# A change to a kernel

A Trainium2 kernel in raw Bass. Each change is traced through the code before it is run; then its result is given, and at the end why.

## The inputs

From the reference program:

~~~python
D_MODEL = 1024
BATCH = 1
SEQ = 128
DEPTH = 1
DEC_BATCH = 1
DEC_SEQ = 1024
PAST_LEN = 128
GRID_W = 64
NH = 4
DK = 128
DV = 256
D_A = NH * DV
CHUNK = 64
POOL_WINDOWS = (2, 4, 8, 16)
POOL_GROUP = 128
D_POOL = POOL_GROUP * len(POOL_WINDOWS)
D_FF = 2816
CONV_W = 3
EPS = 1e-6
IN_SIZES = (NH * DK, NH * DK, D_A, D_A, 2 * NH, 2 * NH, D_POOL, D_MODEL, D_MODEL)
IN_COLS = int(sum(IN_SIZES))
IN_SPLIT_POINTS = [int(s) for s in np.cumsum(IN_SIZES)[:-1]]
kernel_name = 'bidir_mlstm_pool_hybrid_diffusion_step'
_drawn_inputs = setup_inputs
def setup_inputs(seed: int = 0) -> dict:
    key = jax.random.key(seed)
    ks = jax.random.split(key, 32)
    nrm = lambda kk, shape, s: jax.random.normal(kk, shape, jnp.float32) * s
    gain = lambda kk, shape: 1.0 + 0.05 * jax.random.normal(kk, shape, jnp.float32)
    b_i = -1.0 + 0.1 * jax.random.normal(ks[10], (DEPTH, 2 * NH), jnp.float32)
    b_f = jnp.linspace(3.0, 6.0, 2 * NH, dtype=jnp.float32)[None, :] + 0.1 * jax.random.normal(ks[11], (DEPTH, 2 * NH), jnp.float32)
    return {
        'x_prompt': nrm(ks[0], (BATCH, SEQ, D_MODEL), 1.0),
        'x_sample': nrm(ks[1], (DEC_BATCH, DEC_SEQ, D_MODEL), 1.0),
        'state_C': nrm(ks[2], (DEC_BATCH, DEPTH, 2, NH, DK, DV), DK ** -0.5),
        'state_n': nrm(ks[3], (DEC_BATCH, DEPTH, 2, NH, DK), DK ** -0.5),
        'state_m': nrm(ks[4], (DEC_BATCH, DEPTH, 2, NH), 0.5),
        'c': nrm(ks[5], (DEC_BATCH, D_MODEL), 1.0),
        'c_ctx': nrm(ks[6], (D_MODEL,), 1.0),
        'w_ada': nrm(ks[7], (DEPTH, D_MODEL, 6 * D_MODEL), 0.5 * D_MODEL ** -0.5),
        'b_ada': nrm(ks[8], (DEPTH, 6 * D_MODEL), 0.02),
        'g_pre_mix': gain(ks[9], (DEPTH, D_MODEL)),
        'g_post_mix': gain(ks[12], (DEPTH, D_MODEL)),
        'g_pre_ffn': gain(ks[13], (DEPTH, D_MODEL)),
        'g_post_ffn': gain(ks[14], (DEPTH, D_MODEL)),
        'w_in': nrm(ks[15], (DEPTH, D_MODEL, IN_COLS), D_MODEL ** -0.5),
        'b_gates': jnp.concatenate([b_i, b_f], axis=-1),
        'g_head': gain(ks[16], (DEPTH, NH, DV)),
        'w_pool': nrm(ks[17], (DEPTH, len(POOL_WINDOWS), POOL_GROUP, POOL_GROUP), POOL_GROUP ** -0.5),
        'pool_scale': 1.0 + 0.1 * jax.random.normal(ks[18], (DEPTH, D_POOL), jnp.float32),
        'w_br_a': nrm(ks[19], (DEPTH, D_A, D_MODEL), D_A ** -0.5),
        'w_br_b': nrm(ks[20], (DEPTH, D_POOL, D_MODEL), D_POOL ** -0.5),
        'w_out': nrm(ks[21], (DEPTH, D_MODEL, D_MODEL), D_MODEL ** -0.5),
        'w_up': nrm(ks[22], (DEPTH, D_MODEL, 2 * D_FF), D_MODEL ** -0.5),
        'conv_w': nrm(ks[23], (DEPTH, CONV_W, 2 * D_FF), CONV_W ** -0.5),
        'conv_b': nrm(ks[24], (DEPTH, 2 * D_FF), 0.02),
        'w_down': nrm(ks[25], (DEPTH, D_FF, D_MODEL), D_FF ** -0.5),
    }
def setup_inputs(seed=0):
    import zlib
    import numpy as np
    out = dict(_drawn_inputs(seed))
    spreads = {}
    factors = {'state_C': 8.0,
     'state_n': 8.0,
     'state_m': 8.0,
     'g_post_mix': 3.6,
     'g_pre_ffn': 2.813,
     'g_post_ffn': 3.944,
     'g_head': 6.949,
     'conv_b': 7.567,
     'pool_scale': 2.842}
    for name, (base, spread) in spreads.items():
        noise = np.random.default_rng([zlib.crc32(name.encode()), seed]).standard_normal(out[name].shape)
        drawn = base * np.exp(spread * noise) if base else spread * noise
        out[name] = __import__('jax').numpy.asarray(drawn.astype(out[name].dtype))
    for name, factor in factors.items():
        out[name] = (out[name] * factor).astype(out[name].dtype)
    return out
~~~

## The kernel

This version passes the check below. Parts that the changes do not touch are left out, as marked.

~~~python
import numpy as np
import concourse.bass as bass
from concourse import mybir
F32 = mybir.dt.float32
F32R = mybir.dt.float32r
BF16 = mybir.dt.bfloat16
ALU = mybir.AluOpType
ACT = mybir.ActivationFunctionType
P = 128
DM = 1024
KD = DM // P
CTX = 128
LAT = 1024
T = CTX + LAT
NT = T // P
NB = 3
BW = T // NB
TB = BW // P
NH = 4
DK = 128
DV = 256
VW = DV + 1
# ... lines 23 to 32 left out
GR = 36
V_BADA, V_GPM, V_GQM, V_GPF, V_GQF, V_GH, V_PS, V_C = 0, 48, 56, 64, 72, 80, 88, 92
V_W0, V_W1, V_W2, V_CB = 108, 152, 196, 240
NV = 284
H_ID, H_SEL, H_MASK, H_POOL = 0, 128, 128 + 8 * 128, 128 + 10 * 128
# ... lines 38 to 74 left out
    return mains, seg_start
def build(nc, x_prompt, x_sample, state_C, state_n, state_m, c, c_ctx, w_ada, b_ada, g_pre_mix, g_post_mix,
          g_pre_ffn, g_post_ffn, w_in, b_gates, g_head, w_pool, pool_scale, w_br_a, w_br_b, w_out, w_up,
# ... lines 78 to 87 stand in the diff
    for s in range(1, NM):
        raw_items.append(("unit", s))
        if s <= 48 - ADA0:
# ... lines 91 to 98 left out
    use_of = {}
# ... lines 100 to 117 left out
    Q_P1 = 3 * len(uses)
    U_YA = len(uses)
# ... lines 120 to 128 left out
    base = [(nc.sbuf_base + 63) // 64 * 64]
    def place(name, shape, dt=F32, at=None):
        size = int(np.prod(shape[1:])) * (2 if dt == BF16 else 4)
        off = base[0] if at is None else at
        if at is None:
            base[0] += (size + 31) // 32 * 32
        return nc.alloc_sbuf_tensor_at(name, shape, dt, offset=off)
    ident = place("ident", [P, P])
    vT = place("vT", [P, NV])
# ... lines 138 to 143 left out
    stat = place("stat", [P, 4, NT])
# ... lines 145 to 147 left out
    H_hi = place("H_hi", [P, KD, T], F32R)
    H_lo = place("H_lo", [P, KD, T], F32R)
    ring_hi = place("ring_hi", [P, RS, 1024], F32R)
# ... lines 151 to 169 stand in the diff
    Wt = place("Wt", [P, 2, P])
    Et = place("Et", [P, 2, P])
    Pt = place("Pt", [P, 2, P])
    kw = place("kw", [P, 2, P])
    qs = place("qs", [P, 2, P])
    sel = place("sel", [P, 8, P], F32R)
    idbf = place("idbf", [P, P], BF16)
# ... lines 177 to 209 stand in the diff
    x1_dram = nc.dram_tensor("z_x1", (NT, P, DM), F32, kind="Internal").ap()
    S = lambda name: nc.alloc_semaphore(name)
    s_cst, s_vec, s_x, s_wg, s_st0 = S("s_cst"), S("s_vec"), S("s_x"), S("s_wg"), S("s_st0")
    landed = [S(f"landed{i}") for i in range(RS)]
    hi_ready, lo_ready, ada_used = S("hi_ready"), S("lo_ready"), S("ada_used")
    done0, evac0 = S("done0"), S("evac0")
    done1, evac1 = S("done1"), S("evac1")
    done2, evac2 = S("done2"), S("evac2")
    act_seq, dve_seq, pool_seq = S("act_seq"), S("dve_seq"), S("pool_seq")
    vec_done, cond_done, ada0_done, coef1 = S("vec_done"), S("cond_done"), S("ada0_done"), S("coef1")
    ss_done, rt_done, x_scaled = S("ss_done"), S("rt_done"), S("x_scaled")
    t_done, tl_done = S("t_done"), S("tl_done")
    g_lf, g_ready, g_pe, g_tok = S("g_lf"), S("g_ready"), S("g_pe"), S("g_tok")
    ones_done = S("ones_done")
    attB = S("attB")
    attA, attX, attP, attN, attC = S("attA"), S("attX"), S("attP"), S("attN"), S("attC")
# ... lines 226 to 232 stand in the diff
    coef2, gtb_pe, gtb_done = S("coef2"), S("gtb_pe"), S("gtb_done")
    x_in = [S("x_in0"), S("x_in1")]
    x1_ready, x1_stored = S("x1_ready"), [S("x1s0"), S("x1s1")]
# ... lines 236 to 242 stand in the diff
    s_outn = [S("s_outA"), S("s_outB")]
    def tile_cols(w, kt, c0):
        return w.rearrange("(k p) c -> p k c", p=P)[:, 0:kt, c0:c0 + P]
    cols_of = {"q": CQ, "k": CK, "v": CV, "o": CO, "u": CU, "ga": CGA, "gb": CGB}
    def unit_source(s):
# ... lines 248 to 259 stand in the diff
    def row_parts(b):
        return [(0, 1, CTX), (CTX, (BW - CTX) // ROW, ROW)] if b == 0 else [(0, BW // ROW, ROW)]
    def put_out(eng, t):
        eng.wait_ge(fin_o, t + 1)
        dst = y_prompt[0] if t == 0 else y_sample[0, (t - 1) * P:t * P, :]
        eng.dma_start(dst, acc[:, t, :]).then_inc(s_outn[t % 2], 16)
# ... lines 266 to 276 left out
    stage_no = {it: w for w, it in enumerate(stage_order())}
    def n_stage():
        return len(stage_no)
    NORM_AFTER = (4, 7, 8)
    def gate_rows(pe, coef, g0):
        pe.wait_ge(coef2, 1)
        for cond in range(2):
            if g0 + cond:
                pe.wait_ge(gtb_done, g0 + cond)
            for k in range(KD):
                mm = pe.matmul(ps[:, 6 + k // 4, (k % 4) * P:(k % 4 + 1) * P],
# ... lines 288 to 291 left out
    def evac_q(act, q0, dst, scale, exps, done, evac, ps_):
        for b in range(NB):
            act.wait_ge(done, q0 + b + 1)
            kw_ = {} if scale is None else {"scale": scale}
            act.activation(dst[:, b * BW:(b + 1) * BW], ps_[:, b, 0:BW], ACT.Copy, **kw_).then_inc(evac, 1)
            if b == 0:
                exps()
    def free_slot(eng, s):
        p = s - RS
        if p < 0:
# ... lines 302 to 317 stand in the diff
            for v in vecA:
                n = v.shape[0] // P
                sp.dma_start(vecs[at:at + n, 0, :], v.rearrange("(r p) -> r p", p=P)).then_inc(s_vec, 16)
                at += n
            for j, o, v in ((1, 0, conv_w[0, 0]), (1, 44, conv_w[0, 1]), (2, 0, conv_w[0, 2]), (2, 44, conv_b[0])):
                sp.dma_start(vecs[o:o + 44, j, :], v.rearrange("(r p) -> r p", p=P)).then_inc(s_vec, 16)
            sp.dma_start(X0[:, 0, :], x_prompt[0]).then_inc(s_x, 16)
            sp.dma_start(X0[:, 1:NT, :], x_sample[0].rearrange("(t p) d -> p t d", p=P)).then_inc(s_x, 16)
            for n, it in enumerate(raw_items):
# ... lines 327 to 332 left out
                if it[0] == "ada":
                    src, kt = tile_cols(w_ada[0], KD, it[1] * P), KD
                else:
                    src, kt = unit_source(it[1])
# ... lines 337 to 368 left out
        def _(pool):
# ... lines 370 to 376 left out
            for d in range(2):
                pool.dma_start(gbias[32 * d:32 * d + 4, 0:1], bg[4 * d:4 * d + 4, :]).then_inc(s_wg, 16)
                pool.dma_start(gbias[32 * d:32 * d + 4, 1:2], bg[8 + 4 * d:12 + 4 * d, :]).then_inc(s_wg, 16)
                pool.dma_start(m0t[32 * d:32 * d + 4, :], state_m[0, 0, d].rearrange("(r c) -> r c", c=1)).then_inc(s_wg, 16)
            pool.dma_start(wgate[:, :, :], w_in[0].rearrange("(k p) c -> p k c", p=P)[:, :, CG:CG + 16]).then_inc(s_wg, 16)
            pool.dma_start(poolM[:, :, :], consts[:, H_POOL:H_POOL + 8 * P].rearrange("p (m c) -> p m c", c=P)).then_inc(s_wg, 16)
# ... lines 383 to 390 stand in the diff
                for d in range(2):
                    pool.dma_start(Cst[:, d, 0:DV], state_C[0, 0, d, h]).then_inc(c_in, 16)
                    pool.dma_start(Cst[:, d, DV:VW], state_n[0, 0, d, h].rearrange("(r c) -> r c", c=1)).then_inc(c_in, 16)
                pool.wait_ge(attC, 18 * h + 2)
# ... lines 395 to 416 stand in the diff
                src = x_prompt[0] if t == 0 else x_sample[0, (t - 1) * P:t * P, :]
                pool.dma_start(xld[:, t % 2, :], src).then_inc(x_in[t % 2], 16)
                if t >= 1:
                    pool.wait_ge(x1_ready, t)
                    pool.dma_start(x1_dram[t - 1], X1[:, t - 1, :]).then_inc(x1_stored[(t - 1) % 2], 16)
            pool.wait_ge(x1_ready, NT)
            pool.dma_start(x1_dram[NT - 1], X1[:, NT - 1, :]).then_inc(x1_stored[(NT - 1) % 2], 16)
# ... lines 424 to 436 stand in the diff
                if q >= 3:
                    pe.wait_ge(evac0, q - 2)
            def mm3(out, whi, wlo, xhi, xlo, first, last):
# ... lines 440 to 442 left out
            def block_product(out, s, b, kt, xhi, xlo, pieces=None):
                r = s % RS
                for k in range(kt):
                    w = slice(k * P, (k + 1) * P)
                    tok = slice(b * BW, (b + 1) * BW)
                    mm = mm3(out, ring_hi[:, r, w], ring_lo[:, r, w], xhi[:, k, tok], xlo[:, k, tok], k == 0, k == kt - 1)
# ... lines 449 to 521 left out
            def hm_turn(h):
                pe.wait_ge(hscaled, h + 1)
                for j in range(2):
                    turn(None, lambda o, t, j=j: pe.transpose(o, hm[h % 2][:, t, j * P:(j + 1) * P], ident[:, :]),
                         3 * use_of[("hm", 2 * h + j)])
            for m, (kind, idx) in enumerate(mains):
# ... lines 528 to 558 left out
                if m and mains[m - 1][0] == "v":
                    vi = mains[m - 1][1]
                    pe.wait_ge(evac0, 3 * use_of[("main", m - 1)] + 3)
                    turn(None, lambda o, t: pe.transpose(o, sc[vi % 2][:, t * P:(t + 1) * P], ident[:, :]),
                         3 * use_of[("turn", vi)])
# ... lines 564 to 591 stand in the diff
                                 k == 0, k == KD - 1)
                    mm.then_inc(done0, 1)
            for d in range(KD):
                s = S_OUT + d
                pe.wait_ge(lo_ready, s + 1)
                for b in range(NB):
# ... lines 598 to 600 left out
                    for k in range(KD):
# ... lines 602 to 605 left out
                        mm = mm3(ps[:, b, 0:BW], ring_hi[:, r, w], ring_lo[:, r, w], H_hi[:, k, tok], H_lo[:, k, tok],
# ... lines 607 to 667 left out
        def _(act):
            seq = [0]
            def link(ins):
                seq[0] += 1
                ins.then_inc(act_seq, 1)
                act.wait_ge(act_seq, seq[0])
            def hi_split(s):
                if s >= S_FF:
                    return ff_hi(s - S_FF, None)
                n = raw_n(s)
                w = unit_width(s)
                act.wait_ge(landed[n % RS], 16 * (n // RS + 1))
                free_slot(act, s)
                act.activation(ring_hi[:, s % RS, 0:w], raw[:, n % RS, 0:w], ACT.Copy).then_inc(hi_ready, 1)
# ... lines 682 to 741 left out
            def evac_copy(q0, dst, scale=None, func=ACT.Copy):
                for b in range(NB):
                    act.wait_ge(done0, q0 + b + 1)
                    out = dst(b)
                    src = ps[:, b, 0:BW]
                    if len(out.shape) == 3:
                        src = src.rearrange("p (t s) -> p t s", s=P)
                    kw_ = {} if scale is None else {"scale": scale}
                    act.activation(out, src, func, **kw_).then_inc(evac0, 1)
            def hm_evac(h):
                for j in range(2):
                    item = ("hm", 2 * h + j)
                    st = stage_slot(item)
                    q0 = 3 * use_of[item]
                    evac_copy(q0, lambda b: stage[st][:, b * BW:(b + 1) * BW])
                    put(item, q0 + 3)
            def hm_norm(h):
                act.wait_ge(attN, 18 * (h + 1))
# ... lines 760 to 766 stand in the diff
            hi_split(1)
            for m, (kind, idx) in enumerate(mains):
                seg = m - SEG
# ... lines 770 to 773 left out
                if 1 <= m <= 48 - ADA0:
                    j = ADA0 + m - 1
                    act.wait_ge(ada_used, j + 1)
                    act.wait_ge(done0, q0 + 1)
                    act.activation(modT[:, j, :], ps[:, 0, 400:402], ACT.Identity, bias=vT[:, V_BADA + j:V_BADA + j + 1])
                if kind == "gates":
                    act.wait_ge(s_wg, 16 * 9)
# ... lines 781 to 792 stand in the diff
                    def exps():
                        h, i = seg // 9, seg % 9
                        e = h * 9 + i
# ... lines 796 to 822 left out
                if m and mains[m - 1][0] == "v":
                    vi = mains[m - 1][1]
                    q1 = 3 * use_of[("turn", vi)]
                    if vi == 0:
                        act.wait_ge(s_out, 32)
                    evac_copy(q1, lambda b: vaug[(vi // 2) % 2][:, b * TB:(b + 1) * TB, (vi % 2) * P:(vi % 2 + 1) * P])
                if m == 2:
                    act.wait_ge(g_pe, 1)
                    for src, dst, f, sc_ in ((3, a_tok, ACT.Copy, 1.0), (4, en_tok, ACT.Exp, -1.0)):
                        for d in range(2):
# ... lines 833 to 866 stand in the diff
                evac_copy(3 * (U_OUT + d), lambda b: yT[:, d, b * BW:(b + 1) * BW])
                if d == 0:
                    for cond in range(2):
                        act.wait_ge(gtb_pe, cond + 1)
                        act.activation(gtb1[:, cond, :], ps[:, 6:8, :].rearrange("p a b -> p (a b)"), ACT.Copy).then_inc(gtb_done, 1)
# ... lines 872 to 930 left out
        def _(dve):
            seq = [0]
            def link(ins):
                seq[0] += 1
                ins.then_inc(dve_seq, 1)
                dve.wait_ge(dve_seq, seq[0])
            def sub_hi(out, full, hi):
                return dve.tensor_tensor(out, full, hi.bitcast(F32), ALU.subtract)
            def lo_split(s):
                if s >= S_FF:
                    return ff_lo(s - S_FF, None)
                n, w = raw_n(s), unit_width(s)
                dve.wait_ge(hi_ready, s)
                sub_hi(ring_lo[:, s % RS, 0:w], raw[:, n % RS, 0:w], ring_hi[:, s % RS, 0:w]).then_inc(lo_ready, 1)
            def ff_lo(j, i):
                n0, r = N_FF + j, (S_FF + j) % RS
                dve.wait_ge(hi_ready, lin(S_FF + j, 12, i))
                sub_hi(ring_lo[:, r, :], raw[:, n0 % RS, :], ring_hi[:, r, :]).then_inc(lo_ready, 1)
            def rows(col, n):
# ... lines 950 to 956 stand in the diff
            dve.wait_ge(s_wg, 16 * 9)
            dve.memset(ring_hi[:, 0, :].bitcast(F32), 0.0)
            link(dve.memset(ring_lo[:, 0, :].bitcast(F32), 0.0))
# ... lines 960 to 974 left out
            def norm_lo(q0, n0, tile, b):
                for k in range(KD):
                    w = n0 + b * KD + k
                    dve.wait_ge(evac0, q0 + b * KD + k + 1)
                    tok = slice(b * BW, (b + 1) * BW)
                    sub_hi(H_lo[:, k, tok], tile[:, w % 2, :], H_hi[:, k, tok]).then_inc(tl_done, 1)
# ... lines 981 to 1002 stand in the diff
                dve.tensor_copy(mprev[bwd, 1:NT - 1], m3[bwd, 2:NT, 0])
                dve.tensor_tensor(aa, li, bb, ALU.subtract)
                link(dve.tensor_tensor(gg, bb, mm_, ALU.subtract))
                link(dve.tensor_tensor(yy.rearrange("p (t s) -> p t s", s=P), gg.rearrange("p (t s) -> p t s", s=P),
# ... lines 1007 to 1050 left out
            for m, (kind, idx) in enumerate(mains):
# ... lines 1052 to 1055 left out
                if m == SEG - 4:
                    dve.wait_ge(g_tok, 1)
                    dve.wait_ge(s_out, 32)
                    dve.memset(vaug[0][:, :, DV:VW], 1.0)
                    dve.memset(vaug[1][:, :, DV:VW], 1.0).then_inc(ones_done, 1)
                if seg >= 0:
                    h, i = seg // 9, seg % 9
# ... lines 1063 to 1068 stand in the diff
                        dve.wait_ge(hrt, 2 * h + 2)
                        link(dve.reciprocal(hstat[:, 0, :], hstat[:, 1, :]))
# ... lines 1071 to 1111 stand in the diff
                    dve.wait_ge(mixhi, b * KD + k + 1)
                    sub_hi(H_lo[:, k, tok], mixF[:, k, tok], H_hi[:, k, tok]).then_inc(mix_ready, 1)
            for d in range(KD):
# ... lines 1115 to 1119 left out
            for t in range(NT):
# ... lines 1121 to 1137 left out
                    scale_tile(t - 2)
                if t == NT - 1:
                    scale_tile(t - 1)
# ... lines 1141 to 1147 stand in the diff
                    ins.then_inc(dve_ff, 1)
                def settle():
                    dve.wait_ge(dve_ff, lin(n[0], 48, i))
                for half in range(2):
                    for j in splits[half]:
                        ff_lo(j, i)
                    tile = cv if half else cg
                    for b in range(NB):
                        dve.wait_ge(conv_a, lin(6 * f + 3 * half + b + 1, 24, i))
                        def tap(lo, nr, ln, shift):
                            out = tile[:, b * BW + lo:b * BW + lo + nr * ln].rearrange("p (r c) -> p r c", c=ln)
                            src = ps[:, b + 3 * half, lo:lo + nr * ln].rearrange("p (r c) -> p r c", c=ln)
                            if shift < 0:
                                out, src, w = out[:, :, 1:ln], src[:, :, 0:ln - 1], V_W0
                            else:
                                out, src, w = out[:, :, 0:ln - 1], src[:, :, 1:ln], V_W2
                            return dve.scalar_tensor_tensor(out=out, in0=src, scalar=vcol(w + NF * half + f, i), in1=out,
                                                            op0=ALU.mult, op1=ALU.add)
                        parts = row_parts(b)
                        for pt in parts:
                            step(tap(*pt, -1))
                        settle()
                        tok = slice(b * BW, (b + 1) * BW)
                        if half == 0:
                            for pt in parts:
                                ins = tap(*pt, 1)
                            ins.then_inc(conv_g, 1)
                        else:
                            for pt in parts:
                                step(tap(*pt, 1))
# ... lines 1178 to 1183 stand in the diff
            def add_halves(ch, t, i):
                for hb in range(2):
                    dve.wait_ge(done2, lin(NT + 18 * ch + 2 * t + hb + 1, 36, i))
                    cols = slice(hb * 512, (hb + 1) * 512)
                    dve.tensor_tensor(acc[:, t, cols], ps[:, 6 + hb, :], acc[:, t, cols], ALU.add).then_inc(evac2, 1)
            ff_up_dve(0, 0, 0, [[2], [3]], None)
            ff_up_dve(1, 1, 0, [[4], []], None)
            dve.wait_ge(acc_zero, 1)
            with dve.Fori(0, (NC - 1) // 2) as i:
# ... lines 1193 to 1212 stand in the diff
                if t:
                    finish(t - 1)
# ... lines 1215 to 1235 left out
~~~

## The check

Each version is built for the chip and then run in the instruction-level simulator with its race detector on. The run must end, and the outputs must be finite and agree with the reference within bounds. A version can fail by a data race, a semaphore race, a deadlock, NaN or inf, wrong values, a read of memory that it has not written, or a refusal by the build. The simulator fills memory that was never written with NaN and refuses most reads of bytes that still belong to an earlier tile.

## Change 1, to the kernel above

~~~diff
--- before.py
+++ after.py
@@ -78,10 +78,13 @@
           conv_w, conv_b, w_down, consts, y_prompt, y_sample, new_C, new_n, new_m):
     mains, SEG = plan()
     NM = len(mains)
+    SEG_P = SEG + NT * (NH - 1) + 3
     RS = 3
+    LS = 5
     ADA0 = 16
     S_BR = NM
-    S_OUT = S_BR + 16
+    S_YA = S_BR + 8
+    S_OUT = S_YA + 8
     S_FF = S_OUT + 8
     n_units = S_FF + 4 + 6 * (NC - 1) + 2
     raw_items = [("ada", a) for a in range(ADA0)]
@@ -151,19 +154,24 @@
     ring_lo = place("ring_lo", [P, RS, 1024], F32R)
     raw = place("raw", [P, RS, 1024])
     R = base[0]
-    QKVW = T + T + NT * VW
-    qT = [place(f"qT{i}", [P, T]) for i in range(2)]
-    kT = [place(f"kT{i}", [P, T]) for i in range(2)]
-    vaug = [place(f"vaug{i}", [P, NT, VW]) for i in range(2)]
+    qT, kT, vaug, hm = [None, None], [None, None], [None, None], [None, None]
+    for i in range(2):
+        base_of_head1 = base[0]
+        qT[i] = place(f"qT{i}", [P, T])
+        kT[i] = place(f"kT{i}", [P, T])
+        vaug[i] = place(f"vaug{i}", [P, NT, VW])
+        if i == 0:
+            SC0 = base[0]
+            sc = [place(f"sc{j}", [P, T]) for j in range(2)]
+        HM1 = base[0]
+        hm[i] = place(f"hm{i}", [P, NT, DV])
     stage = [place(f"stage{i}", [P, T]) for i in range(2)]
-    SC0 = base[0]
-    sc = [place(f"sc{i}", [P, T]) for i in range(2)]
-    HM0 = base[0]
-    hm = [place(f"hm{i}", [P, NT, DV]) for i in range(2)]
+    base_of_gates = base[0]
     GS = place("GS", [P, T], F32R)
     YS = place("YS", [P, T], F32R)
     a_tok = place("a_tok", [P, NT, 2, NH])
     en_tok = place("en_tok", [P, NT, 2, NH])
+    ST0 = base[0]
     Cst = place("Cst", [P, 2, VW])
     Cctx = place("Cctx", [P, 2, VW])
     AT0 = base[0]
@@ -177,33 +185,38 @@
     maskbf = place("maskbf", [P, 2, P], BF16)
     assert base[0] <= nc.sbuf_usable_end, (base[0], nc.sbuf_usable_end)
     X0 = place("X0", [P, NT, DM], at=R)
-    Gt = place("Gt", [P, 8, T], at=R)
-    vecs = place("vecs", [P, 3, P], at=AT0)
-    tsc = place("tsc", [P, 2, BW], at=SC0)
-    reset = place("reset", [P, T], at=HM0)
-    wgate = place("wgate", [P, KD, 16], at=HM0 + 4 * T)
-    gbias = place("gbias", [P, 2], at=HM0 + 4 * T + 512)
-    m0t = place("m0t", [P, 1], at=HM0 + 4 * T + 544)
-    mprev = place("mprev", [P, NT], at=HM0 + 4 * T + 576)
-    poolM = place("poolM", [P, 8, P], at=HM0 + 9216)
-    wpool = place("wpool", [P, 4, P], at=HM0 + 9216 + 4096)
+    Gt = [place(f"Gt{r}", [P, T], at=(R if r < 4 else base_of_head1) + (r % 4) * 4 * T) for r in range(8)]
+    vecs = place("vecs", [P, 3, P], at=AT0 + 2048)
+    tsc = place("tsc", [P, 2, BW], at=base_of_head1)
+    reset = place("reset", [P, T], at=ST0)
+    wgate = place("wgate", [P, KD, 16], at=ST0 + 4 * T)
+    gbias = place("gbias", [P, 2], at=ST0 + 4 * T + 512)
+    m0t = place("m0t", [P, 1], at=ST0 + 4 * T + 544)
+    mprev = place("mprev", [P, NT], at=ST0 + 4 * T + 576)
+    poolM = place("poolM", [P, 8, P], at=HM1)
+    mask32 = place("mask32", [P, 2 * P], at=HM1 + 6144)
+    wpool = place("wpool", [P, 4, P], at=HM1 + 4096)
     pT_hi = place("pT_hi", [P, 4, T], F32R, at=R)
-    pT_lo = place("pT_lo", [P, 4, T], F32R, at=R + 16 * T)
-    mixF = place("mixF", [P, KD, T], at=R + 32 * T)
-    ld = place("ld", [P, 4, T], at=R + 64 * T)
+    pF = place("pF", [P, 4, T], at=SC0)
+    pT_lo = place("pT_lo", [P, 4, T], F32R, at=SC0)
+    mixF = place("mixF", [P, KD, T], at=SC0 + 16 * T)
+    LD0 = base_of_gates
+    ld = place("ld", [P, LS, T], at=LD0)
+    assert SC0 + 16 * T == base_of_head1 and SC0 + 48 * T <= LD0 and LD0 + 4 * LS * T <= nc.sbuf_usable_end
     yT = place("yT", [P, KD, T], at=R)
-    X1 = place("X1", [P, NT, DM], at=R + 32 * T)
-    gtb1 = place("gtb1", [P, 2, DM], at=R + 64 * T)
-    xld = place("xld", [P, 2, DM], at=R + 64 * T + 8192)
-    tsc2 = place("tsc2", [P, 2, BW], at=R + 80 * T)
+    X1 = place("X1", [P, NT, DM], at=SC0 + 16 * T)
+    gtb1 = place("gtb1", [P, 2, DM], at=LD0)
+    xld = place("xld", [P, 2, DM], at=LD0 + 8192)
+    tsc2 = place("tsc2", [P, 2, BW], at=LD0 + 16 * T)
     acc = place("acc", [P, NT, DM], at=R)
-    fT_hi = place("fT_hi", [P, 2, 2, T], F32R, at=R + 32 * T)
-    fT_lo = place("fT_lo", [P, 2, 2, T], F32R, at=R + 48 * T)
-    cg = place("cg", [P, T], at=R + 64 * T)
-    cv = place("cv", [P, T], at=R + 68 * T)
-    x1ld = place("x1ld", [P, 2, DM], at=R + 64 * T)
-    gtb2 = place("gtb2", [P, 2, DM], at=R + 72 * T)
-    assert R + 72 * T + 8192 <= nc.sbuf_usable_end
+    FF0 = R + 4 * NT * DM
+    fT_hi = place("fT_hi", [P, 2, 2, T], F32R, at=FF0)
+    fT_lo = place("fT_lo", [P, 2, 2, T], F32R, at=FF0 + 16 * T)
+    cg = place("cg", [P, T], at=FF0 + 32 * T)
+    cv = place("cv", [P, T], at=FF0 + 36 * T)
+    x1ld = place("x1ld", [P, 2, DM], at=FF0 + 32 * T)
+    gtb2 = place("gtb2", [P, 2, DM], at=FF0 + 40 * T)
+    assert FF0 + 40 * T + 8192 <= nc.sbuf_usable_end
     ps = nc.alloc_psum_tensor("ps", [P, 8, 512], F32)
     Z = {k: nc.dram_tensor("z_" + k, (n, P, T), F32, kind="Internal").ap()
          for k, n in (("o", 8), ("ga", 8), ("gb", 8), ("hm", 8), ("pool", 4))}
@@ -226,7 +239,8 @@
     c_in, c_out = S("c_in"), S("c_out")
     hss, hrt, hscaled = S("hss"), S("hrt"), S("hscaled")
     stored = [S("stored0"), S("stored1")]
-    ld_in = [S(f"ld_in{i}") for i in range(4)]
+    ld_in = [S(f"ld_in{i}") for i in range(LS)]
+    pf_in, p_hi, p_lo = S("pf_in"), S("p_hi"), S("p_lo")
     ld_used = S("ld_used")
     sgm, hmx, hmhi = S("sgm"), S("hmx"), S("hmhi")
     mixed, mixhi, mix_ready = S("mixed"), S("mixhi"), S("mix_ready")
@@ -236,7 +250,7 @@
     ss2, rt2, vv2 = S("ss2"), S("rt2"), S("vv2")
     acc_zero = S("acc_zero")
     conv_a, conv_g, gel, conv_v, fhi, f_ready = S("conv_a"), S("conv_g"), S("gel"), S("conv_v"), S("fhi"), S("f_ready")
-    dve_ff, fin_ss, fin_rt, fin_o = S("dve_ff"), S("fin_ss"), S("fin_rt"), S("fin_o")
+    dve_ff, fin_ss, fin_rt, fin_m, fin_o = S("dve_ff"), S("fin_ss"), S("fin_rt"), S("fin_m"), S("fin_o")
     x1_in = [S("x1_in0"), S("x1_in1")]
     s_out = S("s_out")
     taps_done = S("taps_done")
@@ -248,12 +262,13 @@
         if s < NM:
             kind, idx = mains[s]
             return tile_cols(w_in[0], KD, cols_of[kind] + idx * P), KD
+        if s < S_YA:
+            return tile_cols(w_br_b[0], 4, (s - S_BR) * P), 4
         if s < S_OUT:
-            d = (s - S_BR) // 2
-            return (tile_cols(w_br_b[0], 4, d * P), 4) if (s - S_BR) % 2 == 0 else (tile_cols(w_br_a[0], KD, d * P), KD)
+            return tile_cols(w_br_a[0], KD, (s - S_YA) * P), KD
         return tile_cols(w_out[0], KD, (s - S_OUT) * P), KD
     def unit_width(s):
-        return 512 if S_BR <= s < S_OUT and (s - S_BR) % 2 == 0 else 1024
+        return 512 if S_BR <= s < S_YA else 1024
     w_up_t = w_up[0].rearrange("(k p) f -> p k f", p=P)
     def lin(at, step, i):
         return at if i is None else i * step + at
@@ -302,16 +317,16 @@
             return
         if p < S_BR or p >= S_OUT:
             eng.wait_ge(done0, unit_done_q(p))
-        elif (p - S_BR) % 2 == 0:
-            eng.wait_ge(done1, 3 * ((p - S_BR) // 2 + 1))
+        elif p < S_YA:
+            eng.wait_ge(done1, 3 * (p - S_BR + 1))
         else:
-            eng.wait_ge(done0, 3 * (U_YA + (p - S_BR) // 2 + 1))
+            eng.wait_ge(done0, 3 * (U_YA + p - S_YA + 1))
     with nc.Block() as block:
         @block.sync
         def _(sp):
             sp.dma_start(ident[:, :], consts[:, H_ID:H_ID + P]).then_inc(s_cst, 16)
             sp.dma_start(stage[1][:, 0:8 * P], consts[:, H_SEL:H_SEL + 8 * P]).then_inc(s_cst, 16)
-            sp.dma_start(sc[1][:, 0:2 * P], consts[:, H_MASK:H_MASK + 2 * P]).then_inc(s_cst, 16)
+            sp.dma_start(mask32[:, :], consts[:, H_MASK:H_MASK + 2 * P]).then_inc(s_cst, 16)
             vecA = [b_ada[0], g_pre_mix[0], g_post_mix[0], g_pre_ffn[0], g_post_ffn[0],
                     g_head[0].rearrange("h v -> (h v)"), pool_scale[0], c_ctx, c[0]]
             at = 0
@@ -383,8 +398,8 @@
             pool.dma_start(wpool[:, :, :], w_pool[0].rearrange("g c d -> c g d")).then_inc(s_wg, 16)
             pool.wait_ge(g_ready, 1)
             nm = new_m[0, 0]
-            pool.dma_start(nm[0].rearrange("(r c) -> r c", c=1), Gt[0:4, 4, CTX - 1:CTX]).then_inc(s_out, 16)
-            pool.dma_start(nm[1].rearrange("(r c) -> r c", c=1), Gt[32:36, 4, 0:1]).then_inc(s_out, 16)
+            pool.dma_start(nm[0].rearrange("(r c) -> r c", c=1), Gt[4][0:4, CTX - 1:CTX]).then_inc(s_out, 16)
+            pool.dma_start(nm[1].rearrange("(r c) -> r c", c=1), Gt[4][32:36, 0:1]).then_inc(s_out, 16)
             for h in range(NH):
                 if h:
                     pool.wait_ge(attN, 18 * h)
@@ -395,22 +410,35 @@
                 for d in range(2):
                     pool.dma_start(new_C[0, 0, d, h], Cctx[:, d, 0:DV]).then_inc(c_out, 16)
                     pool.dma_start(new_n[0, 0, d, h].rearrange("(r c) -> r c", c=1), Cctx[:, d, DV:VW]).then_inc(c_out, 16)
-            pool.wait_ge(evac0, Q_P1)
+                if h == NH - 1:
+                    pool.wait_ge(evac0, 3 * use_of[("hm", 2 * (NH - 2) + 1)] + 3)
+                    for g in range(4):
+                        w = stage_no[("pool", g)]
+                        pool.wait_ge(stored[w % 2], 16 * (w // 2 + 1))
+                        pool.dma_start(pF[:, g, :], Z["pool"][g]).then_inc(pf_in, 16)
+            pool.wait_ge(attN, 2 * NT * NH)
+            pool.wait_ge(attC, 2 * NT * NH)
             pool.wait_ge(c_out, 16 * 4 * NH)
             pool.wait_ge(s_out, 32)
-            n_st = n_stage()
-            for i in range(2):
-                pool.wait_ge(stored[i], 16 * ((n_st + 1 - i) // 2))
-            loads = [Z["pool"][g] for g in range(4)]
-            for k in range(KD):
-                loads += [Z["hm"][k], Z["o"][k]]
+            loads = []
             for d in range(KD):
-                loads += [Z["gb"][d], Z["ga"][d]]
-            for w, src in enumerate(loads):
-                if w >= 4:
-                    pool.wait_ge(ld_used, w - 3)
-                pool.dma_start(ld[:, w % 4, :], src).then_inc(ld_in[w % 4], 16)
-            pool.wait_ge(ld_used, 36)
+                loads += [("gb", d), ("o", d), ("hm", d)]
+            loads += [("ga", d) for d in range(KD)]
+            for w, (what, d) in enumerate(loads):
+                n = stage_no[(what, d)]
+                pool.wait_ge(stored[n % 2], 16 * (n // 2 + 1))
+                if w >= LS:
+                    last, e = loads[w - LS]
+                    if last == "gb":
+                        pool.wait_ge(evac1, NB * (e + 1))
+                    elif last == "o":
+                        pool.wait_ge(hmx, e + 1)
+                    elif last == "hm":
+                        pool.wait_ge(ld_used, e + 1)
+                    else:
+                        pool.wait_ge(ld_used, KD + e + 1)
+                pool.dma_start(ld[:, w % LS, :], Z[what][d]).then_inc(ld_in[w % LS], 16)
+            pool.wait_ge(ld_used, 2 * KD)
             for t in range(NT):
                 if t >= 2:
                     pool.wait_ge(ss2, 2 * (t - 2) + 2)
@@ -424,13 +452,17 @@
             pool.wait_ge(done2, NT)
             pool.memset(acc[:, :, :], 0.0).then_inc(acc_zero, 1)
             pool.wait_ge(f_ready, 3 * NF)
+            def x1_load(t):
+                pool.dma_start(x1ld[:, t % 2, :], x1_dram[t]).then_inc(x1_in[t % 2], 16)
+            x1_load(0)
+            x1_load(1)
             for t in range(NT):
-                if t >= 2:
-                    pool.wait_ge(fin_o, t - 1)
-                pool.dma_start(x1ld[:, t % 2, :], x1_dram[t]).then_inc(x1_in[t % 2], 16)
-                if t >= 1:
-                    put_out(pool, t - 1)
-            put_out(pool, NT - 1)
+                pool.wait_ge(fin_m, t + 1)
+                pool.wait_ge(x1_in[t % 2], 16 * (t // 2 + 1))
+                pool.tensor_tensor(acc[:, t, :], acc[:, t, :], x1ld[:, t % 2, :], ALU.add).then_inc(fin_o, 1)
+                put_out(pool, t)
+                if t + 2 < NT:
+                    x1_load(t + 2)
         @block.tensor
         def _(pe):
             def take0(q):
@@ -564,28 +596,31 @@
                 if m == 2:
                     pe.wait_ge(g_ready, 1)
                     for t in range(NT):
-                        pe.transpose(ps[:, 3, t * GR:(t + 1) * GR], Gt[0:GR, 6, t * P:(t + 1) * P], ident[0:GR, 0:GR])
+                        pe.transpose(ps[:, 3, t * GR:(t + 1) * GR], Gt[6][0:GR, t * P:(t + 1) * P], ident[0:GR, 0:GR])
                     for t in range(NT):
-                        mm = pe.transpose(ps[:, 4, t * GR:(t + 1) * GR], Gt[0:GR, 4, t * P:(t + 1) * P], ident[0:GR, 0:GR])
+                        mm = pe.transpose(ps[:, 4, t * GR:(t + 1) * GR], Gt[4][0:GR, t * P:(t + 1) * P], ident[0:GR, 0:GR])
                     mm.then_inc(g_pe, 1)
-            hm_turn(NH - 1)
             for d in range(KD):
-                s = S_BR + 2 * d
+                s = S_BR + d
                 if d == 0:
-                    pe.wait_ge(ld_used, 4)
+                    pe.wait_ge(p_lo, 4)
+                    pe.wait_ge(attN, 2 * NT * NH)
                 pe.wait_ge(lo_ready, s + 1)
                 for b in range(NB):
                     if d:
                         pe.wait_ge(evac1, 3 * (d - 1) + b + 1)
                     block_product(ps[:, 3 + b, 0:BW], s, b, 4, pT_hi, pT_lo).then_inc(done1, 1)
-                pe.wait_ge(lo_ready, s + 2)
+                if d == 1:
+                    hm_turn(NH - 1)
+            for d in range(KD):
+                s = S_YA + d
+                pe.wait_ge(lo_ready, s + 1)
                 for b in range(NB):
-                    q = 3 * (U_YA + d) + b
-                    take0(q)
-                    r = (s + 1) % RS
+                    take0(3 * (U_YA + d) + b)
+                    r = s % RS
                     for k in range(KD):
                         if d == 0 and b == 0:
-                            pe.wait_ge(ld_used, 4 + 2 * (k + 1))
+                            pe.wait_ge(ld_used, k + 1)
                         w = slice(k * P, (k + 1) * P)
                         tok = slice(b * BW, (b + 1) * BW)
                         mm = mm3(ps[:, b, 0:BW], ring_hi[:, r, w], ring_lo[:, r, w], H_hi[:, k, tok], H_lo[:, k, tok],
@@ -760,7 +795,8 @@
                 for t in range(NT):
                     if t:
                         act.wait_ge(hss, NT * h + t)
-                    act.activation(Wt[:, :, :].rearrange("p a b -> p (a b)"), hm[h % 2][:, t, :], ACT.Square,
+                    out = ps[:, 7, 0:DV] if h == NH - 1 else Wt[:, :, :].rearrange("p a b -> p (a b)")
+                    act.activation(out, hm[h % 2][:, t, :], ACT.Square,
                                    accum_out=hstat[:, 0, t:t + 1]).then_inc(hss, 1)
                 act.wait_ge(hrt, 2 * h + 1)
                 act.activation(hstat[:, 1, :], hstat[:, 0, :], ACT.Sqrt).then_inc(hrt, 1)
@@ -781,12 +817,12 @@
                     for b in range(NB):
                         tok = slice(b * BW, (b + 1) * BW)
                         act.wait_ge(done0, q0 + b + 1)
-                        act.activation(Gt[0:GR, 0, tok], ps[0:GR, b, 0:BW], ACT.Identity, bias=gbias[0:GR, 0:1])
-                        act.activation(Gt[0:GR, 1, tok], ps[64:64 + GR, b, 0:BW], ACT.Identity, bias=gbias[0:GR, 1:2]).then_inc(evac0, 1)
+                        act.activation(Gt[0][0:GR, tok], ps[0:GR, b, 0:BW], ACT.Identity, bias=gbias[0:GR, 0:1])
+                        act.activation(Gt[1][0:GR, tok], ps[64:64 + GR, b, 0:BW], ACT.Identity, bias=gbias[0:GR, 1:2]).then_inc(evac0, 1)
                     act.wait_ge(evac0, q0 + 3)
-                    link(act.activation(Gt[0:GR, 2, :], Gt[0:GR, 1, :], ACT.Abs))
-                    link(act.activation(Gt[0:GR, 2, :], Gt[0:GR, 2, :], ACT.Exp, scale=-1.0))
-                    act.activation(Gt[0:GR, 2, :], Gt[0:GR, 2, :], ACT.Ln, bias=1.0).then_inc(g_lf, 1)
+                    link(act.activation(Gt[2][0:GR, :], Gt[1][0:GR, :], ACT.Abs))
+                    link(act.activation(Gt[2][0:GR, :], Gt[2][0:GR, :], ACT.Exp, scale=-1.0))
+                    act.activation(Gt[2][0:GR, :], Gt[2][0:GR, :], ACT.Ln, bias=1.0).then_inc(g_lf, 1)
                     continue
                 first = [True]
                 if seg >= 0:
@@ -833,34 +869,33 @@
                             ins = act.activation(dst[:, :, d, :], ps[:, src, 0:NT * GR].rearrange("p (t r) -> p t r", r=GR)
                                                  [:, :, 32 * d:32 * d + NH], f, scale=sc_)
                     ins.then_inc(g_tok, 1)
+                if SEG_P <= m < SEG_P + 4:
+                    act.wait_ge(pf_in, 64)
+                    act.activation(pT_hi[:, m - SEG_P, :], pF[:, m - SEG_P, :], ACT.Copy).then_inc(p_hi, 1)
                 if seg >= 0 and seg % 9 == 8:
                     hm_norm(seg // 9)
-            hm_evac(NH - 1)
-            def landed_ld(eng, w):
-                eng.wait_ge(ld_in[w % 4], 16 * (w // 4 + 1))
-            for g in range(4):
-                landed_ld(act, g)
-                act.activation(pT_hi[:, g, :], ld[:, g, :], ACT.Copy).then_inc(hmhi, 1)
             def sig(w):
-                landed_ld(act, w)
-                act.activation(ld[:, w % 4, :], ld[:, w % 4, :], ACT.Sigmoid).then_inc(sgm, 1)
-            sig(5)
-            for k in range(KD):
-                if k + 1 < KD:
-                    sig(5 + 2 * (k + 1))
-                act.wait_ge(hmx, k + 1)
-                act.activation(H_hi[:, k, :], ld[:, (4 + 2 * k) % 4, :], ACT.Copy).then_inc(hmhi, 1)
+                act.wait_ge(ld_in[w % LS], 16 * (w // LS + 1))
+                act.activation(ld[:, w % LS, :], ld[:, w % LS, :], ACT.Sigmoid).then_inc(sgm, 1)
+            sig(0)
+            sig(1)
             for d in range(KD):
-                s = S_BR + 2 * d
-                hi_split(s + 2)
-                sig(20 + 2 * d)
-                sig(21 + 2 * d)
-                hi_split(s + 3)
+                hi_split(S_BR + d + 2)
+                act.wait_ge(hmx, d + 1)
+                act.activation(H_hi[:, d, :], ld[:, (3 * d + 2) % LS, :], ACT.Copy).then_inc(hmhi, 1)
+                if d + 1 < KD:
+                    sig(3 * (d + 1))
+                    sig(3 * (d + 1) + 1)
+                if d == 1:
+                    hm_evac(NH - 1)
+            for d in range(KD):
+                hi_split(S_YA + d + 2)
+                sig(3 * KD + d)
             for b in range(NB):
                 tok = slice(b * BW, (b + 1) * BW)
                 for k in range(KD):
                     if b == 0 and k == 0:
-                        act.wait_ge(ld_used, 36)
+                        act.wait_ge(ld_used, 2 * KD)
                     act.activation(H_hi[:, k, tok], mixF[:, k, tok], ACT.Copy).then_inc(mixhi, 1)
             for d in range(KD):
                 hi_split(S_OUT + d + 2)
@@ -950,7 +985,7 @@
                 return vT[:, col:col + n].unsqueeze(2).to_broadcast([P, n, 2])
             dve.wait_ge(s_cst, 48)
             dve.tensor_copy(idbf[:, :], ident[:, :])
-            dve.tensor_copy(maskbf[:, :, :], sc[1][:, 0:2 * P].rearrange("p (a b) -> p a b", b=P))
+            dve.tensor_copy(maskbf[:, :, :], mask32[:, :].rearrange("p (a b) -> p a b", b=P))
             dve.tensor_copy(sel[:, :, :], stage[1][:, 0:8 * P].rearrange("p (a b) -> p a b", b=P))
             dve.wait_ge(vec_done, 1)
             dve.tensor_copy(vT[:, :], ps[:, 3, 0:NV]).then_inc(vec_done, 1)
@@ -981,22 +1016,23 @@
             for b in range(NB):
                 norm_lo(0, 0, tsc, b)
             def gates():
-                link(dve.memset(Gt[0:GR, 3:5, :], 0.0))
+                dve.memset(Gt[3][0:GR, :], 0.0)
+                link(dve.memset(Gt[4][0:GR, :], 0.0))
                 dve.memset(GS[:, :].bitcast(F32), 0.0)
                 dve.memset(YS[:, :].bitcast(F32), 0.0)
                 dve.wait_ge(g_lf, 1)
-                li, lf, bb, mm_, gg, aa, yy = (Gt[0:GR, r, :] for r in (0, 1, 3, 4, 5, 6, 7))
-                link(dve.scalar_tensor_tensor(out=lf, in0=lf, scalar=0.0, in1=Gt[0:GR, 2, :], op0=ALU.min, op1=ALU.subtract))
+                li, lf, bb, mm_, gg, aa, yy = (Gt[r][0:GR, :] for r in (0, 1, 3, 4, 5, 6, 7))
+                link(dve.scalar_tensor_tensor(out=lf, in0=lf, scalar=0.0, in1=Gt[2][0:GR, :], op0=ALU.min, op1=ALU.subtract))
                 fwd, bwd = slice(0, 4), slice(32, 36)
-                dve.tensor_tensor_scan(Gt[fwd, 3, :], reset[fwd, :], Gt[fwd, 1, :], 0.0, ALU.mult, ALU.add)
-                dve.tensor_tensor_scan(Gt[bwd, 3, :][:, ::-1], reset[bwd, :][:, ::-1], Gt[bwd, 1, :][:, ::-1], 0.0,
+                dve.tensor_tensor_scan(Gt[3][fwd, :], reset[fwd, :], Gt[1][fwd, :], 0.0, ALU.mult, ALU.add)
+                dve.tensor_tensor_scan(Gt[3][bwd, :][:, ::-1], reset[bwd, :][:, ::-1], Gt[1][bwd, :][:, ::-1], 0.0,
                                        ALU.mult, ALU.add)
                 for rw, dr in ((fwd, 1), (bwd, -1)):
                     for lo, hi, init in ((0, CTX, 0.0), (CTX, T, m0t[rw, :])):
-                        a = [Gt[rw, r, lo:hi] if dr == 1 else Gt[rw, r, lo:hi][:, ::-1] for r in (4, 1, 0)]
+                        a = [Gt[r][rw, lo:hi] if dr == 1 else Gt[r][rw, lo:hi][:, ::-1] for r in (4, 1, 0)]
                         ins = dve.tensor_tensor_scan(a[0], a[1], a[2], init, ALU.add, ALU.max)
                 link(ins)
-                m3 = Gt[0:GR, 4, :].rearrange("p (t s) -> p t s", s=P)
+                m3 = Gt[4][0:GR, :].rearrange("p (t s) -> p t s", s=P)
                 dve.tensor_copy(mprev[fwd, 1:2], m0t[fwd, :])
                 dve.tensor_copy(mprev[bwd, NT - 1:NT], m0t[bwd, :])
                 dve.tensor_copy(mprev[fwd, 2:NT], m3[fwd, 1:NT - 1, P - 1])
@@ -1063,6 +1099,10 @@
                     attention_weights(h, i)
                     attention_outputs(h, i, 0)
                     attention_outputs(h, i, 1)
+                    if SEG_P <= m < SEG_P + 4:
+                        g = m - SEG_P
+                        dve.wait_ge(p_hi, g + 1)
+                        sub_hi(pT_lo[:, g, :], pF[:, g, :], pT_hi[:, g, :]).then_inc(p_lo, 1)
                     if i == 8:
                         dve.wait_ge(hss, NT * (h + 1))
                         dve.tensor_scalar(hstat[:, 0, :], hstat[:, 0, :], 1.0 / DV, EPS, ALU.mult, ALU.add).then_inc(hrt, 1)
@@ -1071,41 +1111,41 @@
                         for t in range(NT):
                             ins = dve.tensor_scalar(hm[h % 2][:, t, :], hm[h % 2][:, t, :], hstat[:, 0, t:t + 1], None, ALU.mult)
                         ins.then_inc(hscaled, 1)
-            dve.wait_ge(evac0, Q_P1)
+            dve.wait_ge(evac0, 3 * use_of[("main", NM - 1)] + 3)
             dve.scalar_tensor_tensor(out=coefA2[:, :, :], in0=modT[:, 32:40, :], scalar=1.0, in1=rows(V_GPF, KD),
                                      op0=ALU.add, op1=ALU.mult)
             dve.tensor_tensor(coefG1[:, :, :], modT[:, 16:24, :], rows(V_GQM, KD), ALU.mult)
             dve.tensor_tensor(coefG2[:, :, :], modT[:, 40:48, :], rows(V_GQF, KD), ALU.mult).then_inc(coef2, 1)
-            for g in range(4):
-                dve.wait_ge(hmhi, g + 1)
-                sub_hi(pT_lo[:, g, :], ld[:, g, :], pT_hi[:, g, :]).then_inc(ld_used, 1)
-            for k in range(KD):
-                w = 4 + 2 * k
-                dve.wait_ge(ld_in[w % 4], 16 * (w // 4 + 1))
-                dve.wait_ge(sgm, k + 1)
-                dve.scalar_tensor_tensor(out=ld[:, w % 4, :], in0=ld[:, w % 4, :], scalar=vT[:, V_GH + k:V_GH + k + 1],
-                                         in1=ld[:, (w + 1) % 4, :], op0=ALU.mult, op1=ALU.mult).then_inc(hmx, 1)
-                dve.wait_ge(hmhi, 4 + k + 1)
-                sub_hi(H_lo[:, k, :], ld[:, w % 4, :], H_hi[:, k, :]).then_inc(ld_used, 2)
             for d in range(KD):
-                s = S_BR + 2 * d
-                lo_split(s + 2)
-                wb, wa = (20 + 2 * d) % 4, (21 + 2 * d) % 4
-                dve.wait_ge(sgm, KD + 2 * d + 1)
+                wb, wo, wh = 3 * d % LS, (3 * d + 1) % LS, (3 * d + 2) % LS
+                dve.wait_ge(ld_in[wh], 16 * ((3 * d + 2) // LS + 1))
+                dve.wait_ge(sgm, 2 * d + 2)
+                dve.scalar_tensor_tensor(out=ld[:, wh, :], in0=ld[:, wh, :], scalar=vT[:, V_GH + d:V_GH + d + 1],
+                                         in1=ld[:, wo, :], op0=ALU.mult, op1=ALU.mult).then_inc(hmx, 1)
+                lo_split(S_BR + d + 2)
+                if d == 4:
+                    dve.wait_ge(evac0, Q_P1)
+                if d == 6:
+                    for i in range(2):
+                        dve.wait_ge(stored[i], 16 * ((len(stage_no) + 1 - i) // 2))
                 for b in range(NB):
                     tok = slice(b * BW, (b + 1) * BW)
                     dve.wait_ge(done1, 3 * d + b + 1)
-                    dve.tensor_tensor(ld[:, wb, tok], ps[:, 3 + b, 0:BW], ld[:, wb, tok], ALU.mult).then_inc(evac1, 1)
-                lo_split(s + 3)
-                dve.wait_ge(sgm, KD + 2 * d + 2)
+                    dve.tensor_tensor(mixF[:, d, tok], ps[:, 3 + b, 0:BW], ld[:, wb, tok], ALU.mult).then_inc(evac1, 1)
+                dve.wait_ge(hmhi, d + 1)
+                sub_hi(H_lo[:, d, :], ld[:, wh, :], H_hi[:, d, :]).then_inc(ld_used, 1)
+            for d in range(KD):
+                lo_split(S_YA + d + 2)
+                wa = (3 * KD + d) % LS
+                dve.wait_ge(sgm, 2 * KD + d + 1)
                 for b in range(NB):
                     tok = slice(b * BW, (b + 1) * BW)
                     q = 3 * (U_YA + d) + b + 1
                     dve.wait_ge(done0, q)
                     dve.tensor_tensor(ld[:, wa, tok], ps[:, b, 0:BW], ld[:, wa, tok], ALU.mult).then_inc(evac0, 1)
                     dve.wait_ge(evac0, q)
-                    ins = dve.tensor_tensor(mixF[:, d, tok], ld[:, wa, tok], ld[:, wb, tok], ALU.add)
-                ins.then_inc(ld_used, 2)
+                    ins = dve.tensor_tensor(mixF[:, d, tok], ld[:, wa, tok], mixF[:, d, tok], ALU.add)
+                ins.then_inc(ld_used, 1)
             for b in range(NB):
                 for k in range(KD):
                     tok = slice(b * BW, (b + 1) * BW)
@@ -1141,7 +1181,7 @@
                     scale_tile(t)
                 if t in NORM_AFTER:
                     norm_lo(Q_N2, 3 * KD, tsc2, NORM_AFTER.index(t))
-            def ff_up_dve(f, e, slot, splits, i):
+            def ff_up_dve(f, e, slot, splits, i, before_last=None):
                 n = [12 * f]
                 def step(ins):
                     n[0] += 1
@@ -1178,6 +1218,8 @@
                             settle()
                             dve.wait_ge(gel, lin(3 * f + b + 1, 12, i))
                             dve.tensor_tensor(cv[:, tok], cg[:, tok], cv[:, tok], ALU.mult).then_inc(conv_v, 1)
+                            if before_last and b == NB - 1:
+                                before_last()
                             dve.wait_ge(fhi, lin(3 * f + b + 1, 12, i))
                             sub_hi(fT_lo[:, slot, e, tok], cv[:, tok], fT_hi[:, slot, e, tok]).then_inc(f_ready, 1)
                 assert n[0] == 12 * (f + 1)
@@ -1193,20 +1235,19 @@
                 for cc in range(2):
                     j = 4 + 6 * cc
                     ff_up_dve(2 + 2 * cc, 0, 1 - cc, [[j + 1, j + 2], [j + 3]], i)
-                    ff_up_dve(3 + 2 * cc, 1, 1 - cc, [[j + 4], [j + 5]], i)
-                    ff_lo(j + 6, i)
-                    for t in range(NT):
+                    ff_up_dve(3 + 2 * cc, 1, 1 - cc, [[j + 4], [j + 5]], i, lambda: add_halves(cc, 0, i))
+                    for t in range(1, NT):
                         add_halves(cc, t, i)
+                        if t == 2:
+                            ff_lo(j + 6, i)
             ff_lo(5 + 6 * (NC - 1), None)
             def finish(t):
                 dve.wait_ge(fin_rt, 2 * t + 1)
                 dve.tensor_scalar(stat[:, 1, t:t + 1], stat[:, 0, t:t + 1], 1.0 / DM, EPS, ALU.mult, ALU.add).then_inc(fin_ss, 1)
                 dve.wait_ge(fin_rt, 2 * t + 2)
                 link(dve.reciprocal(stat[:, 3, t:t + 1], stat[:, 2, t:t + 1]))
-                link(dve.scalar_tensor_tensor(out=acc[:, t, :], in0=acc[:, t, :], scalar=stat[:, 3, t:t + 1],
-                                              in1=gtb2[:, 0 if t == 0 else 1, :], op0=ALU.mult, op1=ALU.mult))
-                dve.wait_ge(x1_in[t % 2], 16 * (t // 2 + 1))
-                dve.tensor_tensor(acc[:, t, :], acc[:, t, :], x1ld[:, t % 2, :], ALU.add).then_inc(fin_o, 1)
+                dve.scalar_tensor_tensor(out=acc[:, t, :], in0=acc[:, t, :], scalar=stat[:, 3, t:t + 1],
+                                         in1=gtb2[:, 0 if t == 0 else 1, :], op0=ALU.mult, op1=ALU.mult).then_inc(fin_m, 1)
             dve.wait_ge(gtb_done, 4)
             for t in range(NT):
                 add_halves(NC - 1, t, None)
~~~

### Trace

1. Hunks in order.
- Constants `SEG_P`, `LS = 5`, `S_YA`; units reordered (8 `w_br_b`, then 8 `w_br_a`); `unit_source`, `unit_width`, `free_slot` follow.
- SBUF: per-head groups interleaved; `Gt` split; `vecs`, `tsc`, `reset`, `poolM`, `mask32`, `pF`, `pT_lo`, `mixF`, `ld`, `X1` moved or new.
- New semaphores `pf_in`, `p_hi`, `p_lo`, `fin_m`, five `ld_in`.
- Pool: `pF` loads, new `ld` order and waits, final add with `put_out`, `x1_load`.
- PE: branch b (banks 3-5) first, `hm_turn(3)` at d == 1, then branch a (banks 0-2).
- Act: last Square into bank 7, `pT_hi` copies, new sig/H_hi loop, `hm_evac(3)` at d == 1.
- DVE: `pT_lo`, new mix loops, `before_last`, moved `ff_lo`, shorter `finish`.

2. Addresses from R. [P,T] is 4608 B; `vaug` 9252, padded 9280; `hm` 9216. qT0 0, kT0 4608, vaug0 9216, SC0 18496, hm0 27712, head 1 36928, vaug1 46144, HM1 55424, stages 64640 and 69248, LD0 73856. Asserts: 18496+18432 = 36928 holds; 18496+55296 = 73792 ≤ 73856 holds. `ld` ends at 96896; the placed tiles after LD0 sum to 9216+576+4160+5120+4096+256+512 = 23936, ending 97792, unchanged in total. `gtb2` ends 36864+46080+8192 = 91136, as before. Space fits.

3. Early aliases. ST0 = 83648, AT0 = 87808. `reset` 83648-88256; `wgate` through `mprev` 88256-88868; `vecs` 89856-91392: disjoint. `poolM` 55424-59520, `wpool` to 61568, `mask32` to 62592, all inside hm1 and above X0 (0-36864). `tsc` lies over Gt[4]; `norm_lo(0, 0, tsc, b)` precedes `gates()` on DVE, and the gate matmuls need `H_lo`. Gt[6] covers vaug1 up to 50752; vaug1's ones column is set after `g_tok` and `s_out` 32. The waits for kT0, qT1 and kT1 over Gt are left out.

4. `pF` covers sc0, sc1 and hm0. Does the load overwrite head 2's hm0 too early? It waits for evac0 of `("hm", 5)`, the last evacuation of hm0's transposes. `pT_hi` covers qT0, kT0, vaug0 of head 2; its copy needs `pf_in` 64, issued by Pool after `attN` 54 and `attC` 56. SEG_P is seg 30..33, inside head 3 (27..35). `pT_lo` is in place over `pF`, after `p_hi` g+1. PE waits `p_lo` 4. Where `hm_turn(2)` stands in the main loop is left out; the `pf_in` wait at seg 30 needs it earlier.

5. Slots of `ld`, w = 3d+{0,1,2}. w=5 (hm1, slot 0) waits evac1 3 (gb0 read); w=6 waits hmx 1; w=7 waits ld_used 1. w=24 (ga0, slot 4) follows w=19 (o6): hmx 7; w=28 follows hm7: ld_used 8; w=29 follows ga0: ld_used 9. Totals: ld_used 8+8 = 16, sgm 16+8. The DVE reads `ld[wb]` after sgm 2d+2, covering sig(3d). `ld` covers GS, YS, Cst, Cctx, Wt..sel; Pool first waits attN 72, attC 72, c_out 256.

6. Cycle test. Act: hi_split(S_BR+2) needs done0 of main NM-1. d=0: H_hi0 needs hmx 1 (w=2 loaded, sig 0,1). sig(3), sig(4): slots free. d=1: hi_split(S_BR+3) needs done1 3; hmx 2 needs w=5, after evac1 3: reached. sig(6), sig(7) need hmx 1, ld_used 1, both from DVE d=0. Then `hm_evac(3)` needs `hm_turn(3)`, after PE d=1, which needs evac1 1..3 and lo_ready of S_BR+1. PE d=2 needs lo_split(S_BR+2), done in DVE d=0. Loads of hm6, hm7 (w=20, 23) come after those stores; DVE d=4 waits Q_P1, met by then. No cycle in the printed lines; `put` is left out.

7. `mixF` spans 36928-73792. mixF[0..3] cover qT1, kT1, vaug1 (to 55360): written after done1, which follows `pe.wait_ge(attN, 72)`. mixF[4], [5] cover hm1: `dve.wait_ge(evac0, Q_P1)` at d == 4. mixF[6] (64576-69184) and [7] cover the stages: both `stored` totals at d == 6. H_hi[d] is overwritten after done0 of the last main, through hi_split(S_BR+2)'s `free_slot`; H_lo follows hmhi. In branch a the add reads mixF[d], written long before, and the DVE's own evac0 wait precedes it. mixhi copies wait ld_used 16; H_hi's last PE reader is before done0, seen by the DVE.

8. Bank 7. Head 3's Squares write `ps[:, 7, 0:DV]` in fp32, legal for ScalarE, after attN 72, each after the first waiting hss. `gate_rows` writes banks 6-7 after coef2, which the DVE raises after waiting hss 36: ordered. Which attention results use bank 7 is left out. `ld` slot 3 covers Wt, no longer written by head 3's norm.

9. Final loop on Pool. The add waits fin_m t+1 and x1_in 16·(t//2+1): t=0 16, t=8 80. `put_out` waits fin_o t+1, so `x1_load(t+2)` is issued after the add has read that slot. Both operands are SBUF, legal for GpSimd. Semaphore x1_in[0]: the second increment is issued after Pool's own wait at 16. `x1ld` lies over cg/cv, guarded by `f_ready` 3·NF. fT_hi now starts at 36864 while X1 starts at 36928; Pool waits x1_ready 9 but the `x1_stored` waits are left out, and the overlap existed with a 64 B shift. yT (0-36864) covers pT_hi and pT_lo, whose readers precede on PE through evac1 and ld_used.

10. FF loop on DVE. `add_halves(cc, 0, i)` now sits before the fhi wait of the last block and needs done2 NT+18cc+1, +2: down matmuls of chunk cc, slot cc, whose f_ready came earlier; the up matmuls of this pair are done. Its weights come from splits up to j+5, all issued before. `ff_lo(j+6)` now follows t=0..2: slot (j+6)%3 equals that of j+3. If PE needed lo of j+6 before done2 of t ≤ 2, it would hang; the PE lines are left out. Unit j+6 = 4+6(cc+1) is the first of the next group, since `ff_lo(5+6(NC-1))` follows it after the loop. In `finish`, the scale reads stat[3] after `link`, and acc after fin_rt waits.

11. Semaphore ambiguity. `pf_in` is waited only at its full 64. hmhi now has 8 single increments from Act. evac1 comes from the DVE alone. `stored` waits use per-slot counts w//2+1. `dve.wait_ge(evac0, 3*use_of[main NM-1]+3)` guards modT, written by Act at m ≤ 32, long before.

12. Weighing. No printed line gives a certain fault: asserts hold, counts match, no wait cycle appears. Possible faults rest on omitted lines: the new aliases over Gt and hm1, bank 7, and `hm_turn(2)` timing. The riskiest new access is `mixF[:, d, tok]` over hm1 and the stages, closed by `dve.wait_ge(evac0, Q_P1)` and the `stored` waits. The forecast is a pass, with a data race the likeliest alternative.

Verdict before the run: it passes the check (chance of passing: 57 in 100).

### Result

The version failed with a data race.

~~~text
RaceCondition: Single-core race (core 0)
WRITE(Gt4_97) without proper synchronization with prior op READ(tsc_102) which is DVE instruction #44, but this WRITE is only synchronized with DVE instructions through #43.
Prior Instruction I-11191 : DVE TensorTensor wait:S[evac0]>=23 out=[dt.float32r@H_lo_62_set+7680:[[9216, 128], [1, 384]]] in=[dt.float32@tsc_102_set:[[768, 128], [1, 384]], dt.float32@H_hi_61_set+7680:[[9216, 128], [1, 384]]] op=AluOpType.subtract  update:S[tl_done]++1
Current Instruction I-11199 : DVE Memset out=[dt.float32@Gt4_97_set:[[1152, 36], [1, 1152]]] mode=Const constant=0  update:S[dve_seq]++1
~~~

## Trying a fix

The message names DVE #44, a `norm_lo` subtract that waits `evac0` 23 (b = 2, k = 6) and reads `tsc[:, 0, :]`, and the DVE memset of `Gt[4]`, ordered only through #43. The change's `tsc` line and split `Gt` both start at `base_of_head1`: `tsc` takes 3072 of the 4608 bytes of `Gt[4]`. Formerly they were disjoint. Program order does not finish a DVE read before a later DVE write, so the memset must wait for `tl_done`, 3 x 8 = 24 subtracts, the k = 7 one included. A wait keeps the layout. One printed move makes another alias: `X1` now ends at 73792, while `cg` starts at 73728, so the store of `X1[:, 8, :]` shares 64 B with it, likely unguarded. `X1` at `R + 32 * T` ends at 73728 again.

~~~diff
--- before.py
+++ after.py
@@ -205,5 +205,5 @@
     assert SC0 + 16 * T == base_of_head1 and SC0 + 48 * T <= LD0 and LD0 + 4 * LS * T <= nc.sbuf_usable_end
     yT = place("yT", [P, KD, T], at=R)
-    X1 = place("X1", [P, NT, DM], at=SC0 + 16 * T)
+    X1 = place("X1", [P, NT, DM], at=R + 32 * T)
     gtb1 = place("gtb1", [P, 2, DM], at=LD0)
     xld = place("xld", [P, 2, DM], at=LD0 + 8192)
@@ -1018,4 +1018,5 @@
             def gates():
                 dve.memset(Gt[3][0:GR, :], 0.0)
+                dve.wait_ge(tl_done, NB * KD)
                 link(dve.memset(Gt[4][0:GR, :], 0.0))
                 dve.memset(GS[:, :].bitcast(F32), 0.0)
~~~

All 24 `tl_done` increments precede the wait in the DVE's own program, so it ends and orders both buffers' last reads before the memset. `X1` at 36864 meets `yT`'s end exactly and stays clear of `gtb1`; the old `pT_lo` and `mixF` bytes under it are read before the output units finish. No tile grows. The remaining risk is a later fault in the many moved aliases whose guards rest on left-out lines, so a pass is somewhat likelier than not. Chance of passing: 64 in 100.

The patched version passed the check.

The run confirms that the 24-count wait closes the reported race and that no other fault showed in the check; the version was not run on a chip. The wait cures it. The `X1` hunk removes a real 64 B alias with `cg`, but "likely unguarded" guesses at left-out lines. The need of that hunk is unproven.

## Why change 1 failed

The deciding rule comes from the message: for the race detector, program order on the DVE does not order a write after an earlier instruction's read; a wait or an explicit drain must. Before the change separate addresses protected these lines, so no wait was needed. `link` waits only after its own instruction and so orders nothing ahead of the memset.

Harm on a chip is unsettled. The Trainium skill, "PSUM — Partial Sum Buffer", calls the VectorE queue strict FIFO. "VectorE: DVE Perf Modes" measures a same-engine read-after-write going stale, and one intervening op removed it; here the order is write after read, and the `Gt[3]` memset intervenes.

The trace in hindsight. Step 3 found the alias and closed it wrongly: "`norm_lo(0, 0, tsc, b)` precedes `gates()` on DVE, and the gate matmuls need `H_lo`." It took issue order as completion order, and it took the first writer of those bytes to come after the gate matmuls. The printed first writer of `Gt[4]` is the DVE's own memset, placed before `dve.wait_ge(g_lf, 1)`. Listing that memset's waits would have shown none on `tl_done`.

Step 12 is false in "No printed line gives a certain fault" and in resting the `Gt` aliases on omitted lines. Step 9's "the overlap existed with a 64 B shift" is loose: `X1` and `fT_hi` both started at R+36864 before, and the shift also pushed the end of `X1` over `cg`, which it had not touched.

The addresses of steps 2 and 3 recount correctly. The other suspects (`mixF`, bank 7, hm1) stand unchanged in the patched version.

To carry over. When a raw Bass change moves an SBUF buffer onto another's bytes, find, for all the shared bytes, the first writes under the new name by compute instructions and the semaphore waits or explicit drains, direct or through another engine, that order them after the last reads and writes under the old name by earlier instructions, even when both run on the same engine. A `link`-style wait placed after the write does not count.
